# A change to a kernel

A Trainium2 kernel in raw Bass. Each change is traced through the code before it is run; then its result is given, and at the end why.

## The inputs

From the reference program:

~~~python
D_MODEL = 1024
BATCH = 1
SEQ = 512
DEPTH = 1
PLE_DIM = 256
ATTN_HEADS = 8
ATTN_HEAD_DIM = 64
ATTN_WIDTH = ATTN_HEADS * ATTN_HEAD_DIM
Q_BLOCK = 128
CONV_WIDTH = ATTN_WIDTH
CONV_K = 3
N_BRANCH = 2
PEER_HEADS = 8
PEER_NKEYS = 128
PEER_N_EXPERTS = PEER_NKEYS * PEER_NKEYS
PEER_QDIM = 256
PEER_HALF = PEER_QDIM // 2
PEER_TOPK = 16
TOKEN_CHUNK = 128
EPS = 1e-6
IN_SIZES = [ATTN_WIDTH, ATTN_WIDTH, ATTN_WIDTH, ATTN_HEADS,
            CONV_WIDTH, CONV_WIDTH, CONV_WIDTH, D_MODEL, D_MODEL]
IN_TOTAL = sum(IN_SIZES)
IN_SPLITS = np.cumsum(IN_SIZES)[:-1].tolist()
kernel_name = "fox_shortconv_peer_hybrid"
_drawn_inputs = setup_inputs
def setup_inputs(seed: int = 0) -> dict:
    key = jax.random.key(seed)
    ks = jax.random.split(key, 20)
    D = D_MODEL
    f32 = jnp.float32
    nrm = lambda k, shape, s: jax.random.normal(k, shape, f32) * s
    return {
        "x": nrm(ks[0], (BATCH, SEQ, D), 1.0),
        "p": nrm(ks[1], (DEPTH, BATCH, SEQ, PLE_DIM), 1.0),
        "g_mix": 1.0 + nrm(ks[2], (DEPTH, D), 0.02),
        "w_in": nrm(ks[3], (DEPTH, D, IN_TOTAL), D ** -0.5),
        "b_f": jax.random.uniform(ks[4], (DEPTH, ATTN_HEADS), f32, 1.0, 6.0),
        "conv_w": nrm(ks[5], (DEPTH, CONV_K, CONV_WIDTH), CONV_K ** -0.5),
        "w_branch": nrm(ks[6], (DEPTH, N_BRANCH, ATTN_WIDTH, D), ATTN_WIDTH ** -0.5),
        "w_out": nrm(ks[7], (DEPTH, D, D), D ** -0.5),
        "g_ffn": 1.0 + nrm(ks[8], (DEPTH, D), 0.02),
        "w_peer_q": nrm(ks[9], (DEPTH, D, PEER_HEADS, PEER_QDIM), D ** -0.5),
        "peer_k1": nrm(ks[10], (DEPTH, PEER_HEADS, PEER_NKEYS, PEER_HALF), PEER_HALF ** -0.5),
        "peer_k2": nrm(ks[11], (DEPTH, PEER_HEADS, PEER_NKEYS, PEER_HALF), PEER_HALF ** -0.5),
        "peer_u": nrm(ks[12], (DEPTH, PEER_N_EXPERTS, D), D ** -0.5),
        "peer_v": nrm(ks[13], (DEPTH, PEER_N_EXPERTS, D), PEER_HEADS ** -0.5),
        "g_ple": 1.0 + nrm(ks[14], (DEPTH, D), 0.02),
        "w_ple_gate": nrm(ks[15], (DEPTH, D, D), D ** -0.5),
        "w_ple_proj": nrm(ks[16], (DEPTH, PLE_DIM, D), PLE_DIM ** -0.5),
        "g_final": 1.0 + nrm(ks[17], (D,), 0.02),
    }
def setup_inputs(seed=0):
    import zlib
    import numpy as np
    out = dict(_drawn_inputs(seed))
    spreads = {}
    factors = {'g_ple': 42.925, 'g_final': 8.249}
    for name, (base, spread) in spreads.items():
        noise = np.random.default_rng([zlib.crc32(name.encode()), seed]).standard_normal(out[name].shape)
        drawn = base * np.exp(spread * noise) if base else spread * noise
        out[name] = __import__('jax').numpy.asarray(drawn.astype(out[name].dtype))
    for name, factor in factors.items():
        out[name] = (out[name] * factor).astype(out[name].dtype)
    return out
~~~

## The kernel

This version passes the check below. Parts that the changes do not touch are left out, as marked.

~~~python
from contextlib import ExitStack
import concourse.bass as bass
from concourse import mybir
F32 = mybir.dt.float32
F32R = mybir.dt.float32r
BF16 = mybir.dt.bfloat16
U32 = mybir.dt.uint32
ALU = mybir.AluOpType
ACT = mybir.ActivationFunctionType
AX = mybir.AxisListType
P = 128
T = 512
TT = T // P
D = 1024
DC = D // P
HEADS = 8
PAIRS = HEADS // 2
HD = 64
CW = 512
CC = CW // P
TAPS = 3
PH = 8
NK = 128
TOPK = 16
HK = PH * TOPK
EPS = 1e-6
MASKED = -3.0e38
UW = 1024
U_V = 0
U_MIX = U_V + 4
N_MIX = 5 * PAIRS
U_MERGE = U_MIX + N_MIX
N_MERGE = 3 * DC
U_OUT = U_MERGE + N_MERGE
U_PQ = U_OUT + DC
N_PQ = 2 * PH
U_DENSE = U_PQ + N_PQ
GB = 8
GROUPS = NK // GB
EARLY = GROUPS - 1
DENSE = T - P
IN_BUFS = 8
IN_LAG = 4
LEAD = 4
LOW_LAG = 1
POOL_U = 5
PACE = 3.95
TAIL_U = 18
LAST = 4
RING = 8
TILE_ORDER = (1, 2, 3, 0)
BATCH = 16
BATCHES = HK // BATCH
ROWS = 8
ROW_LAG = 5
U_V0 = U_DENSE + NK
U_PLE = U_DENSE + 2 * NK
U_GATE = U_PLE + 3
N_UNITS = U_GATE + DC
END_ORDER = (1, 2, 0, 3)
RAW = 4
SL = 8
MIX = ["q", "k"]
for _i in range(PAIRS):
    MIX += ["C", "x"] + (["q", "k"] if _i < PAIRS - 1 else []) + ["B"]
PAIR_CHUNKS = [36, 36, 40, 32]
AHEAD = 6
def pair_share(pair, s):
    start, n = sum(PAIR_CHUNKS[:pair]), PAIR_CHUNKS[pair]
    ahead = AHEAD if pair == 0 else 0
    def before(s):
        return start if s == 0 else start + ahead + (n - ahead) * s // (2 * TT)
    return range(before(s), before(s + 1))
GT = 32
CH = T // GT
ZERO = 1024
ZEROS = NK * DENSE // ZERO
HEAD_ORDER = [(0, 0), (0, 1), (0, 2), (0, 3), (1, 0), (0, 4), (1, 1), (0, 5), (1, 2), (0, 6)]
HEAD_ORDER += [(2, 0), (1, 3), (0, 7), (2, 1), (1, 4), (2, 2), (1, 5), (2, 3), (1, 6), (2, 4), (1, 7), (2, 5), (2, 6), (2, 7)]
def pace(i):
    return 6 + (i * 4 // 13 if i < 160 else 49 + (i - 160) * 2 // 7)
def picks_at(step):
    return [k for k in range(HK) if (k // 2 if k < BATCH else BATCH // 2 + (k - BATCH) * 7 // 8) == step]
def rows_at(step):
    return [k for k in range(HK) if BATCH // 2 + k * 7 // 8 == step]
def batch_at(step):
    return [b for b in range(BATCHES) if BATCH // 2 + 3 + BATCH * 7 // 8 * b == step]
def low_by_dve(n):
    return n >= U_DENSE + POOL_U + SL
def lows_before(n, by_dve):
    return sum(low_by_dve(k) == by_dve for k in range(n))
EXP_AT = (3, 16, 32, 48)
def peer_block_kernel(nc, xT, pT, stream, w_f, b_f, conv_w, gains, keysT, gate_dram, gelu_dram, outT):
    ctx = ExitStack()
    with ctx:
        def sb(name, shape, dt, where=ctx):
            return where.enter_context(nc.sbuf_tensor(name, shape, dt))
        score_dram = nc.dram_tensor("score_dram", (NK, P, T), F32, kind="Internal").ap()
        gates = nc.dram_tensor("gates", (P, NK, DENSE), F32, kind="Internal").ap()
        def sem(name):
            return ctx.enter_context(nc.semaphore(name))
# ... lines 102 to 108 left out
        wh = sb("wh", [P, SL, UW], F32R)
        wl = sb("wl", [P, SL, UW], F32R)
        ones = sb("ones", [P, P], F32)
        mean_w = sb("mean_w", [P, 1], F32)
        eps = sb("eps", [P, 1], F32)
        factor = sb("factor", [P, TT], F32)
# ... lines 115 to 154 left out
        merged = sb("merged", [P, DC, T], F32, mrg)
        sig_a = sb("sig_a", [P, 2, T], F32, mrg)
        sig_c = sb("sig_c", [P, 2, T], F32, mrg)
        mrg.close()
        mix.close()
        gout = sb("gout", [P, 4, T], F32)
        score_at = sb("score_at", [P, HK], U32)
        row_at = sb("row_at", [P, HK], U32)
        pick_g = sb("pick_g", [P, HK], F32)
        picked = sb("picked", [P, HK], F32)
        pick_w = sb("pick_w", [P, HK], F32)
        ssq2 = sb("ssq2", [P, TT], F32)
        std2 = sb("std2", [P, TT], F32)
        ssq3 = sb("ssq3", [P, 2, TT], F32)
        bias3 = sb("bias3", [P, TT], F32)
        std3 = sb("std3", [P, TT], F32)
        spare = sb("spare", [P, 2 * TT + 1], F32)
        gate_at = sb("gate_at", [P, TT - 1, HK], U32)
        gate_val = sb("gate_val", [P, TT - 1, HK], F32)
        rt = ExitStack()
        zeros = sb("zeros", [P, ZERO], F32, rt)
        rs = ExitStack()
        keys = sb("keys", [P, N_PQ, NK], F32, rs)
        qT = gout[:, 2:4, :]
        scores = sb("scores", [P, 2, TT, NK], F32, rs)
        cand = sb("cand", [P, PH, TOPK, TOPK], F32, rs)
        v12 = sb("v12", [P, TT, N_PQ, TOPK], F32, rs)
        i12 = sb("i12", [P, TT, N_PQ, TOPK], U32, rs)
        i12b = sb("i12b", [P, N_PQ, TOPK], BF16, rs)
        top = sb("top", [P, PH, TOPK], F32, rs)
        topj = sb("topj", [P, PH, TOPK], U32, rs)
        rank = sb("rank", [P, 2, HK], U32, rs)
        rankb = sb("rankb", [P, 2, HK], BF16, rs)
        onehot = sb("onehot", [P, HK, TOPK], BF16, rs)
        gsum = sb("gsum", [P, 2, PH], F32, rs)
        chosen = sb("chosen", [P, 2, 2, HK], F32, rs)
        alone = sb("alone", [P, HK], F32, rs)
        earlier = sb("earlier", [P, HK], F32, rs)
        rs.close()
        rt.close()
        ex = ExitStack()
        gate = sb("gate", [P, IN_BUFS, DENSE], F32, ex)
        score_in = sb("score_in", [P, IN_BUFS, DENSE], F32, ex)
        act_h = sb("act_h", [P, RING, DENSE], F32R, ex)
        act_l = sb("act_l", [P, RING, DENSE], F32R, ex)
        sparse_sum = sb("sparse_sum", [P, D], F32, ex)
        outb = sb("outb", [P, 4, T], F32, ex)
        ex.close()
        pl = ExitStack()
        hf2 = sb("hf2", [P, 2, T], F32, pl)
        sg = sb("sg", [P, 2, T], F32, pl)
        upd = sb("upd", [P, 2, T], F32, pl)
        emb1 = sb("emb1", [P, TT, T], F32, pl)
        squares = sb("squares", [P, D], F32, pl)
        pl.close()
        emb = [gout, emb1]
        normed = [sg[:].rearrange("p a t -> p (a t)"), upd[:].rearrange("p a t -> p (a t)")]
        xt = [sparse_sum[:]] + [x[:, 2 * t:2 * t + 2, :].rearrange("p a t -> p (a t)") for t in range(1, TT)]
        pairs = [ctx.enter_context(nc.psum_tensor(f"pair{b}", [P, D], F32)) for b in range(4)]
        psum = [pairs[b // 2][:, b % 2 * T:(b % 2 + 1) * T] for b in range(8)]
# ... lines 215 to 221 left out
        unit_used = sem("unit_used")
# ... lines 223 to 232 left out
        h_ready = sem("h_ready")
        xh_ready = sem("xh_ready")
        xl_ready = sem("xl_ready")
# ... lines 236 to 260 left out
        wo_out = sem("wo_out")
        pq_out = sem("pq_out")
        sc_ready = sem("sc_ready")
        sc_out = sem("sc_out")
# ... lines 265 to 271 left out
        sc_used = sem("sc_used")
# ... lines 273 to 315 left out
        dve_own = sem("dve_own")
        block = ctx.enter_context(nc.Block())
        def by_act(m):
            return sum(k in "qkC" for k in MIX[:m])
        def by_dve(m):
            return sum(k in "xB" for k in MIX[:m])
        def wait_mix_out(eng, m):
            if MIX[m] in "qkC":
                eng.wait_ge(mix_act, by_act(m) + 1)
            else:
                eng.wait_ge(mix_dve, by_dve(m) + 1)
        def wait_low(eng, n):
            if low_by_dve(n):
                eng.wait_ge(low_own, lows_before(n + 1, True))
            else:
                eng.wait_ge(lo_done, lows_before(n + 1, False))
        @block.sync
        def _(sp):
            def load_x(i):
                sp.dma_start(x[:, 2 * i:2 * i + 2, :], xT[2 * i:2 * i + 2].rearrange("c p t -> p c t")).then_inc(x_in[i], 16)
            def load_block(b):
                if b >= IN_BUFS:
                    sp.wait_ge(w_done, b - IN_BUFS + 1)
                elif b == 0:
                    for r in range(TT - 1):
                        sp.wait_ge(scattered[r], 16 * HK)
                sp.wait_ge(score_kept[b % 4], 16 * (b // 4 + 1))
                sp.dma_start(score_in[:, b % IN_BUFS, :], score_dram[b, :, P:]).then_inc(score_back[b % IN_BUFS], 16)
                sp.dma_start(gate[:, b % IN_BUFS, :], gates[:, b, :]).then_inc(gate_in[b % IN_BUFS], 16)
            gates_flat = gates.rearrange("b a t -> b (a t)")
            def clear_gates(i):
                if i == 0:
                    sp.wait_ge(zero_set, 1)
                sp.dma_start(gates_flat[:, ZERO * i:ZERO * (i + 1)], zeros[:]).then_inc(zero_out, 16)
# ... lines 350 to 381 left out
        def _(pool):
# ... lines 383 to 401 left out
            def low(n):
                if low_by_dve(n):
                    return
                pool.wait_ge(hi_done, n + 1)
                nc.gpsimd.tensor_tensor(wl[:, n % SL, :], raw[:, n % RAW, :], wh[:, n % SL, :].bitcast(F32),
                                        ALU.subtract).then_inc(lo_done, 1)
            gate_list = gates.rearrange("b a t -> (b a t)").unsqueeze(1)
            def scatter(i):
# ... lines 410 to 416 left out
                if i == 0 or pace(i) > pace(i - 1):
                    pool.wait_ge(unit_used, U_DENSE + pace(i))
                k = TOPK * h + i % TOPK
                nc.gpsimd.indirect_dma_start(gate_list, bass.IndirectOffsetOnAxis(ap=gate_at[:, r, k:k + 1], axis=0),
                                             gate_val[:, r, k:k + 1], None).then_inc(scattered[r], 16)
            for n in range(U_PQ + SL):
                low(n)
            pool.wait_ge(unit_used, U_PQ)
            nc.gpsimd.memset(zeros[:], 0.0).then_inc(zero_set, 1)
            for n in range(U_PQ + SL, U_DENSE + SL):
# ... lines 427 to 433 left out
            def pick(k):
                nc.gpsimd.indirect_dma_start(picked[:, k:k + 1], None, score_list,
                                             bass.IndirectOffsetOnAxis(ap=score_at[:, k:k + 1], axis=0)).then_inc(picks_in[k // BATCH], 16)
            def fetch_row(k):
                if k >= ROWS:
                    pool.wait_ge(row_added, k - ROWS + 1)
                nc.gpsimd.indirect_dma_start(rows[:, k % ROWS, :], None, row_list,
                                             bass.IndirectOffsetOnAxis(ap=row_at[:, k:k + 1], axis=0)).then_inc(rows_in[k % ROWS], 16)
            pool.wait_ge(pick_ready, 2)
            pool.wait_ge(unit_used, U_V0)
            for i in range(4):
                pool.wait_ge(score_kept[i], 16 * (NK // 4))
            for step in range(NK):
                if step >= 1:
                    pool.wait_ge(unit_used, U_V0 + step)
                for k in picks_at(step):
                    pick(k)
# ... lines 451 to 453 left out
        def _(pe):
            def three(out, ah, al, bh, bl, start, stop):
                nc.tensor.matmul(out, ah, bh, start=start, stop=False)
                nc.tensor.matmul(out, ah, bl, start=False, stop=False)
                return nc.tensor.matmul(out, al, bh, start=False, stop=stop)
            def w(part, n, c):
                return part[:, n % SL, c * P:(c + 1) * P]
            def project(n, bank, c0=0, c1=DC):
                for c in range(c0, c1):
                    if c == 0:
                        wait_low(pe, n)
                    last = three(psum[bank][:], w(wh, n, c), w(wl, n, c), hh[:, c, :], hl[:, c, :], c == 0, c == DC - 1)
                if c1 == DC:
                    last.then_inc(unit_used, 1)
                return last
            def project_pair(n, bank, chunks_ready, before):
                wait_low(pe, n + 1)
                for c in range(DC):
                    pe.wait_ge(chunks_ready, before + c + 1)
                    for k in range(2):
                        last = three(psum[bank + k][:], w(wh, n + k, c), w(wl, n + k, c), hh[:, c, :], hl[:, c, :],
                                     c == 0, c == DC - 1)
                        if c == DC - 1:
                            last.then_inc(unit_used, 1)
            def norm_sums(k):
                pe.wait_ge(sq_used, DC * (k + 1))
                for tt in range(TT):
                    last = nc.tensor.matmul(psum[6][:, tt:tt + 1], rstd[:, tt * P:(tt + 1) * P], mean_w[:], start=True, stop=True)
                last.then_inc(sum_ready, 1)
            def norm_rows(k):
                for tt in range(TT):
                    cols = slice(tt * P, (tt + 1) * P)
                    pe.wait_ge(diag_ready, TT * k + tt + 1)
                    last = nc.tensor.matmul(psum[7][:, cols], ones[:], rstd[:, cols], start=True, stop=True)
                last.then_inc(row_ready, 1)
            def values(j, part, weights, first, last_part):
                for c in (2 * j, 2 * j + 1):
                    if part is hl:
                        pe.wait_ge(xl_ready, c + 1)
                    elif first:
                        pe.wait_ge(xh_ready, c + 1)
                    for tt in range(TT):
                        last = nc.tensor.matmul(psum[tt][:], part[:, c, tt * P:(tt + 1) * P],
                                                weights[:, U_V + j, (c % 2) * CW:(c % 2 + 1) * CW],
                                                start=first and c == 0, stop=last_part and c == DC - 1)
                return last
            pe.wait_ge(consts2, 6)
            for j in range(4):
# ... lines 502 to 506 left out
                wait_low(pe, U_V + j)
                values(j, hh, wl, False, True).then_inc(unit_used, 1)
                if j == 1:
                    norm_rows(0)
            pe.wait_ge(wf_split, 1)
            for c in range(DC):
                pe.wait_ge(h_ready, c + 1)
                last = three(psum[6][0:HEADS, :], wf_h[:, c, :], wf_l[:, c, :], hh[:, c, :], hl[:, c, :], c == 0, c == DC - 1)
            last.then_inc(f_ready, 1)
# ... lines 516 to 528 left out
            def rows(e):
                return slice(0, HD + 2) if e == 0 else slice(0, P)
            def transposes(g):
                e, qi = (g // TT) % 2, g % TT
                pe.wait_ge(probs_ready, g + 1)
                if g >= 1:
                    pe.wait_ge(pT_out, g)
                for kj in range(qi + 1):
                    last = nc.tensor.transpose(psum[5][:, kj * P:(kj + 1) * P], probs[g % 3][:, kj * P:(kj + 1) * P], ident[:])
                last.then_inc(pT_ready, 1)
            def values(g):
                pair, e, qi = g // (2 * TT), (g // TT) % 2, g % TT
                pe.wait_ge(pT_out, g + 1)
                if g % (2 * TT) == 0 and pair >= 2:
                    pe.wait_ge(pair_out, pair - 1)
                head = 2 * pair + e
                for kj in range(qi + 1):
                    last = nc.tensor.matmul(psum[6 + pair % 2][HD * e:HD * (e + 1), qi * P:(qi + 1) * P],
                                            v_sb[:, kj, head * HD:(head + 1) * HD], probsT[:, kj * P:(kj + 1) * P],
                                            start=kj == 0, stop=kj == qi)
                last.then_inc(pv_done, 1)
            for pair in range(PAIRS):
                for s in range(2 * TT):
# ... lines 552 to 558 left out
                    if s == 0:
                        pe.wait_ge(aug_in[pair % 2], 64 * (pair // 2 + 1))
                        wait_mix_out(pe, 5 * pair if pair else 1)
                    if g >= 2:
                        pe.wait_ge(exp_done, g - 1)
# ... lines 564 to 579 left out
            for dc in range(DC):
                n, b = U_MERGE + 3 * dc, 4 * (dc % 2)
                if dc >= 2:
                    pe.wait_ge(mg_out, dc - 1)
                if dc >= 1:
                    project(n, b)
                    project(n + 1, b + 1)
                wait_low(pe, n + 2)
                if dc == 0:
                    pe.wait_ge(exp_done, 2 * TT * PAIRS)
                for br, bh, bl in ((1, conv_h, conv_l), (0, attn_h, attn_l)):
                    if dc == 0 and br == 0:
                        pe.wait_ge(pair_out, PAIRS)
                    for c in range(CC):
                        last = three(psum[b + 2 + br][:], w(wh, n + 2, br * CC + c), w(wl, n + 2, br * CC + c),
                                     bh[:, c, :], bl[:, c, :], c == 0, c == CC - 1)
                last.then_inc(unit_used, 1)
            pe.wait_ge(mg_out, DC - 1)
            project_pair(U_OUT, 0, ml_ready, 0)
            for dc in range(2, DC):
                if dc >= 4:
                    pe.wait_ge(wo_out, dc - 3)
                project(U_OUT + dc, dc % 4)
            norm_sums(1)
            norm_rows(1)
            def score(n):
                pe.wait_ge(pq_out, n + 1)
                if n == 0:
                    pe.wait_ge(keys_in, 16)
                if n >= 2:
                    pe.wait_ge(sc_out, n - 1)
                for tt in range(TT):
                    last = nc.tensor.matmul(psum[2 + n % 2][:, tt * NK:(tt + 1) * NK], qT[:, n % 2, tt * P:(tt + 1) * P],
                                            keys[:, n, :], start=True, stop=True)
                last.then_inc(sc_ready, 1)
            pe.wait_ge(wo_out, DC)
            project_pair(U_PQ, 0, h_ready, DC)
            score(0)
            for n in range(2, N_PQ):
                pe.wait_ge(pq_out, n - 1)
                project(U_PQ + n, n % 2)
                score(n - 1)
            score(N_PQ - 1)
            def score_chunk(u, c, which):
                if c == 0 and which == 0:
                    if u < 2:
                        pe.wait_ge(pq_out, N_PQ)
                    else:
                        pe.wait_ge(early_done, u - 1)
                    wait_low(pe, U_DENSE + u)
                weights, halves = ((wh, hh), (wh, hl), (wl, hh))[which]
                last = nc.tensor.matmul(psum[u % 2][:], w(weights, U_DENSE + u, c), halves[:, c, :],
                                        start=c == 0 and which == 0, stop=c == DC - 1 and which == 2)
                if c == DC - 1 and which == 2:
                    last.then_inc(unit_used, 1)
            pe.wait_ge(sc_out, N_PQ)
            def turn_x(tile, pair):
                for c in range(DC):
                    last = nc.tensor.matmul(pairs[pair][:, c * P:(c + 1) * P], x[:, c, tile * P:(tile + 1) * P], ident[:],
                                            start=c % 4 == 0, stop=tile == 0 and c % 4 == 3)
                return last
            for u in range(NK):
                for c in range(DC):
# ... lines 643 to 650 left out
            def block_values(b, tile):
                at = slice((tile - 1) * P, tile * P)
                for half in range(2):
                    cols = slice(half * T, (half + 1) * T)
                    last = three(pairs[tile][:, cols], act_h[:, b % RING, at], act_l[:, b % RING, at],
                                 wh[:, (U_V0 + b) % SL, cols], wl[:, (U_V0 + b) % SL, cols], False, b == NK - 1)
                return last
            for b in range(NK - LAST):
                wait_low(pe, U_V0 + b)
                pe.wait_ge(wsplit, b + 1)
                for tile in range(1, TT):
# ... lines 662 to 664 left out
                    last = block_values(b, tile)
                last.then_inc(unit_used, 1)
            def turn(rows, pair, done, right=None):
                for c in range(DC):
                    if c == 4 and right is not None:
                        pe.wait_ge(right3, right)
                    last = nc.tensor.transpose(pairs[pair][:, c * P:(c + 1) * P], rows[:, c * P:(c + 1) * P], ident[:])
                    if c % 4 == 3:
                        last.then_inc(done, 1)
            def turn2(i):
                pe.wait_ge(normed2, i + 1)
                if i >= 2:
                    pe.wait_ge(hf2_ready, 2 * (i - 1))
                elif i == 0:
                    pe.wait_ge(wsplit, NK)
                turn(normed[i % 2], i % 2, turned2)
            for tile in range(1, TT):
                for b in range(NK - LAST, NK):
# ... lines 683 to 686 left out
                    if tile == TT - 1:
                        last.then_inc(unit_used, 1)
                    elif b == NK - 1:
                        last.then_inc(v_done, 1)
# ... lines 691 to 695 left out
            def weights(part, n, parts, k, order):
                return part[:, n % SL, :].rearrange(order, j=4, k=parts)[:, k]
            def embedding(half, tile):
                i = TT * half + tile
                if i >= 2:
                    pe.wait_ge(emb_out, i - 1)
                bank = psum[4 + i % 2].rearrange("p (j w) -> p j w", j=4)
                for k in range(2):
                    at = slice(k * T + tile * P, k * T + (tile + 1) * P)
                    n = U_PLE + 1 + half
                    last = three(bank, wh[:, U_PLE % SL, at], wl[:, U_PLE % SL, at],
                                 weights(wh, n, 2, k, "p (j k w) -> p k j w"), weights(wl, n, 2, k, "p (j k w) -> p k j w"),
                                 k == 0, k == 1)
                last.then_inc(emb_ready, 1)
# ... lines 710 to 733 left out
            def turn3(i):
                pe.wait_ge(left3, i + 1)
                if i >= 2:
                    pe.wait_ge(out_ready, 2 * (i - 1))
                turn(xt[END_ORDER[i]], i % 2, turned3, 1 if i == TT - 1 else None)
# ... lines 739 to 747 left out
        def _(act):
# ... lines 749 to 751 left out
            def high(n):
                act.wait_ge(raw_in[n % RAW], 16 * (n // RAW + 1))
                nc.scalar.activation(wh[:, n % SL, :], raw[:, n % RAW, :], ACT.Copy).then_inc(hi_done, 1)
            def next_high(n):
                if n + SL < N_UNITS:
                    act.wait_ge(unit_used, n + 1)
                    high(n + SL)
            def square(k, c):
                if c >= 2:
                    act.wait_ge(sq_used, DC * k + c - 1)
                nc.scalar.activation(psum[4 + c % 2], x[:, c, :], ACT.Square).then_inc(sq_ready, 1)
            def root(k):
                act.wait_ge(sum_ready, k + 1)
                nc.scalar.activation(factor[:], psum[6][:, 0:TT], ACT.Sqrt, bias=eps[:]).then_inc(std_ready, 1)
            def normed_high(k, c):
                act.wait_ge(hf_ready, DC * k + c + 1)
                nc.scalar.activation(hh[:, c, :], psum[4 + c % 2], ACT.Copy).then_inc(hh_ready, 1)
            def plain_high(k, high_part, c):
                nc.scalar.activation(high_part[:, c, :], x[:, c, :], ACT.Copy, scale=gain[:, k, c:c + 1]).then_inc(xh_ready, 1)
            act.wait_ge(consts, 6)
            nc.scalar.activation(spare[:, 0:1], eps[:], ACT.Sqrt)
# ... lines 773 to 791 left out
            for c in range(DC):
                if c == 6:
                    act.wait_ge(unit_used, U_V + 4)
                    for tt in range(TT):
                        last = nc.scalar.activation(v_sb[:, tt, :], psum[tt][:], ACT.Copy, scale=factor[:, tt:tt + 1])
                    last.then_inc(v_out, 1)
                elif c % 2 == 0:
                    act.wait_ge(unit_used, U_V + c // 2 + 1)
                normed_high(0, c)
                if c < 4:
# ... lines 802 to 805 left out
            act.wait_ge(f_ready, 1)
            nc.scalar.activation(f_row[:], psum[6][0:HEADS, :], ACT.Copy).then_inc(f_out, 1)
            act.wait_ge(f_abs, 1)
            nc.scalar.activation(fe[:], fa[:], ACT.Exp, scale=-1.0).then_inc(f_exp, 1)
            act.wait_ge(f_exp, 1)
            nc.scalar.activation(fa[:], fe[:], ACT.Ln, bias=ones[:, 0:1]).then_inc(f_ln, 1)
            def gate_rows(pair):
                if pair == 0:
                    act.wait_ge(cum_out, 2)
                if pair >= 2:
                    act.wait_ge(logits_ready, 2 * TT * (pair - 1))
                for e, (rq, rk) in enumerate(((HD, HD + 1), (0, 1))):
                    h = 2 * pair + e
                    act.dma_start(qa[rq:rq + 1, pair % 2, e, :], cum[h:h + 1, :]).then_inc(aug_in[pair % 2], 16)
                    act.dma_start(ka[rk:rk + 1, pair % 2, e, :], ncum[h:h + 1, :]).then_inc(aug_in[pair % 2], 16)
            def mix_out(m):
                act.wait_ge(unit_used, U_MIX + m + 1)
                kind = MIX[m]
                pair = (m + 3) // 5 if kind in "qk" else (m - 2) // 5
                if kind == "C":
                    if pair >= 1:
                        act.wait_ge(mix_dve, 2 * pair - 1)
                    nc.scalar.activation(c_in, psum[m % 3][:], ACT.Copy).then_inc(mix_act, 1)
                    return
                dst = qa if kind == "q" else ka
# ... lines 831 to 845 left out
            def probs_out(g):
                act.wait_ge(pT_ready, g + 1)
                if g >= 1:
                    act.wait_ge(pv_done, g)
                qi = g % TT
                nc.scalar.activation(probsT[:, 0:(qi + 1) * P], psum[5][:, 0:(qi + 1) * P], ACT.Copy).then_inc(pT_out, 1)
            for pair in range(PAIRS):
                for s in range(2 * TT):
# ... lines 854 to 873 left out
            for dc in range(DC):
                b = 4 * (dc % 2)
                for k, buf in enumerate((sig_a, sig_c)):
                    act.wait_ge(unit_used, U_MERGE + 3 * dc + k + 1)
                    if dc >= 2:
                        act.wait_ge(mg_out, dc - 1)
                    elif dc == 0:
                        act.wait_ge(pv_done, 2 * TT * PAIRS)
                        act.wait_ge(mix_dve, by_dve(len(MIX)))
                    nc.scalar.activation(buf[:, dc % 2, :], psum[b + k][:], ACT.Sigmoid).then_inc(sig_done, 1)
                    next_high(U_MERGE + 3 * dc + k)
                if dc < DC - 1:
                    next_high(U_MERGE + 3 * dc + 2)
            for c in range(DC):
                if c == 0:
                    act.wait_ge(unit_used, U_OUT - 1)
                elif c == DC - 1:
                    next_high(U_OUT - 1)
                act.wait_ge(mg_out, c + 1)
                nc.scalar.activation(hh[:, c, :], merged[:, c, :], ACT.Copy).then_inc(mh_ready, 1)
            act.dma_start(keys[:], keysT).then_inc(keys_in, 16)
            for c in range(DC):
                act.wait_ge(wo_out, c + 1)
                square(1, c)
                if c < DC - 1:
                    next_high(U_OUT + c)
            root(1)
            for c in range(DC):
                normed_high(1, c)
            next_high(U_OUT + DC - 1)
            def score_out(n):
                act.wait_ge(sc_ready, n + 1)
                if n >= 2:
                    act.wait_ge(sc_used, n - 1)
                nc.scalar.activation(scores[:, n % 2], psum[2 + n % 2][:].rearrange("p (t n) -> p t n", t=TT),
                                     ACT.Copy).then_inc(sc_out, 1)
            for n in range(N_PQ):
                act.wait_ge(unit_used, U_PQ + n + 1)
                if n >= 2:
                    act.wait_ge(sc_ready, n - 1)
                nc.scalar.activation(qT[:, n % 2, :], psum[n % 2][:], ACT.Copy).then_inc(pq_out, 1)
                next_high(U_PQ + n)
                if n >= 1:
                    score_out(n - 1)
            score_out(N_PQ - 1)
            def scores_out(u):
                act.wait_ge(unit_used, U_DENSE + u + 1)
                if u >= 4:
                    act.wait_ge(score_kept[u % 4], 16 * (u // 4))
                nc.scalar.activation(gout[:, u % 4, :], psum[u % 2][:], ACT.Copy).then_inc(early_done, 1)
                next_high(U_DENSE + u)
                act.wait_ge(early_done, u + 1)
                act.dma_start(score_dram[u], gout[:, u % 4, :]).then_inc(score_kept[u % 4], 16)
            def act_bank(b):
                return psum[6 + b % 2 if b < LEAD else b % 2][:, 0:DENSE]
            def gelu(b):
                if b >= NK:
                    return
                act.wait_ge(score_back[b % IN_BUFS], 16 * (b // IN_BUFS + 1))
                if b == LEAD:
                    act.wait_ge(early_done, NK)
                elif 2 <= b < LEAD or b > LEAD + 1:
                    act.wait_ge(wsplit, b - 1)
                nc.scalar.activation(act_bank(b), score_in[:, b % IN_BUFS, :], ACT.Gelu).then_inc(gelu_done, 1)
            def high_act(b):
                if b >= NK:
                    return
                act.wait_ge(w_done, b + 1)
                if b >= RING:
                    act.wait_ge(unit_used, U_V0 + b - RING + 1)
                nc.scalar.activation(act_h[:, b % RING, :], act_bank(b), ACT.Copy).then_inc(wcopy, 1)
            for u in range(NK):
                for r in range(TT):
# ... lines 947 to 950 left out
                if u == NK - TAIL_U + 2:
                    act.wait_ge(x_turned, 1)
                    nc.scalar.activation(sparse_sum[:], pairs[2][:], ACT.Copy).then_inc(sum_copied, 1)
                step = u - NK
                if step >= -LEAD:
# ... lines 956 to 969 left out
            def std_of(tile):
                if tile == 0:
                    act.wait_ge(row_added, HK)
                else:
                    act.wait_ge(x_copied, tile)
                    act.wait_ge(squared2, tile)
                nc.scalar.activation(squares[:], xt[tile], ACT.Square, accum_out=ssq2[:, tile:tile + 1]).then_inc(squared2, 1)
                act.wait_ge(squared2, tile + 1)
                nc.scalar.activation(std2[:, tile:tile + 1], ssq2[:, tile:tile + 1], ACT.Sqrt, bias=eps[:],
                                     scale=1.0 / D).then_inc(std2_ready, 1)
            def high2(i):
                cols = slice(END_ORDER[i] * P, (END_ORDER[i] + 1) * P)
                for half in range(2):
                    act.wait_ge(hf2_ready, 2 * i + half + 1)
                    nc.scalar.activation(hh[:, 4 * half:4 * (half + 1), cols],
                                         hf2[:, half, :].rearrange("p (c t) -> p c t", c=4), ACT.Copy).then_inc(hh2_ready, 1)
            def embeddings(half, tiles):
                for tile in tiles:
                    i = TT * half + tile
                    act.wait_ge(emb_ready, i + 1)
                    nc.scalar.activation(emb[half][:, tile, :], psum[4 + i % 2], ACT.Copy).then_inc(emb_out, 1)
            std_of(0)
            for n in range(U_PLE - SL, U_PLE - LAST):
# ... lines 993 to 1010 left out
            def std3_of(i):
                act.wait_ge(squared3, TT + i + 1)
                nc.scalar.activation(std3[:, i:i + 1], ssq3[:, 1, i:i + 1], ACT.Sqrt, bias=bias3[:, i:i + 1],
                                     scale=1.0 / D).then_inc(std3_ready, 1)
            for step in range(2 * TT):
                half, i = divmod(step, TT)
# ... lines 1017 to 1035 left out
            right = xt[END_ORDER[TT - 1]][:, T:D]
            nc.scalar.activation(right, right, ACT.Copy, scale=std3[:, TT - 1:TT]).then_inc(right3, 1)
        @block.vector
        def _(dve):
            chain = [0]
            def mark(ins):
                chain[0] += 1
                ins.then_inc(dve_own, 1)
            def link(ins):
                mark(ins)
                dve.wait_ge(dve_own, chain[0])
            def add_square(k, c):
                dve.wait_ge(sq_ready, DC * k + c + 1)
                if c == 0:
                    nc.vector.tensor_copy(rstd[:], psum[4]).then_inc(sq_used, 1)
                else:
                    dve.wait_ge(sq_used, DC * k + c)
                    nc.vector.tensor_tensor(rstd[:], psum[4 + c % 2], rstd[:], ALU.add).then_inc(sq_used, 1)
            def norm(k):
                dve.wait_ge(std_ready, k + 1)
                link(nc.vector.reciprocal(factor[:], factor[:]))
                for tt in range(TT):
                    nc.vector.tensor_scalar(rstd[:, tt * P:(tt + 1) * P], ident[:], factor[:, tt:tt + 1], None,
                                            ALU.mult).then_inc(diag_ready, 1)
                dve.wait_ge(row_ready, k + 1)
                for c in range(DC + 1):
                    if c < DC:
                        if c >= 2:
                            dve.wait_ge(h_ready, DC * k + c - 1)
                        nc.vector.scalar_tensor_tensor(out=psum[4 + c % 2], in0=x[:, c, :], scalar=gain[:, k, c:c + 1],
                                                       in1=psum[7][:], op0=ALU.mult, op1=ALU.mult).then_inc(hf_ready, 1)
                    if c >= 1:
                        dve.wait_ge(hf_ready, DC * k + c)
                        dve.wait_ge(hh_ready, DC * k + c)
                        nc.vector.tensor_tensor(hl[:, c - 1, :], psum[4 + (c - 1) % 2], hh[:, c - 1, :].bitcast(F32),
                                                ALU.subtract).then_inc(h_ready, 1)
            def plain_low(k, high_part, low_part, c):
                dve.wait_ge(xh_ready, DC * k + c + 1)
                nc.vector.scalar_tensor_tensor(out=low_part[:, c, :], in0=x[:, c, :], scalar=gain[:, k, c:c + 1],
                                               in1=high_part[:, c, :].bitcast(F32), op0=ALU.mult,
                                               op1=ALU.subtract).then_inc(xl_ready, 1)
            for i in range(2):
                plain_low(0, hh, hl, 2 * i)
# ... lines 1079 to 1108 left out
            def mix_out(m):
                kind, pair = MIX[m], (m - 2) // 5
                dve.wait_ge(unit_used, U_MIX + m + 1)
                if kind == "x":
                    dve.wait_ge(mix_act, by_act(m))
# ... lines 1114 to 1124 left out
            def pair_done(pair):
                dve.wait_ge(pv_done, 2 * TT * (pair + 1))
                bank = psum[6 + pair % 2]
                link(nc.vector.tensor_copy(attn_h[:, pair, :], bank[:]))
                nc.vector.tensor_tensor(attn_l[:, pair, :], bank[:], attn_h[:, pair, :].bitcast(F32),
                                        ALU.subtract).then_inc(pair_out, 1)
# ... lines 1131 to 1150 left out
            pair_done(PAIRS - 1)
            def split_merged(c):
                dve.wait_ge(mg_out, c + 1)
                dve.wait_ge(mh_ready, c + 1)
                nc.vector.tensor_tensor(hl[:, c, :], merged[:, c, :], hh[:, c, :].bitcast(F32), ALU.subtract).then_inc(ml_ready, 1)
            for dc in range(DC):
                b = 4 * (dc % 2)
                if dc == DC - 1:
                    for c in range(DC - 1):
                        split_merged(c)
                dve.wait_ge(unit_used, U_MERGE + 3 * dc + 3)
                dve.wait_ge(sig_done, 2 * dc + 2)
                mark(nc.vector.tensor_tensor(sig_a[:, dc % 2, :], psum[b + 2][:], sig_a[:, dc % 2, :], ALU.mult))
                link(nc.vector.tensor_tensor(sig_c[:, dc % 2, :], psum[b + 3][:], sig_c[:, dc % 2, :], ALU.mult))
                nc.vector.tensor_tensor(merged[:, dc, :], sig_a[:, dc % 2, :], sig_c[:, dc % 2, :], ALU.add).then_inc(mg_out, 1)
            split_merged(DC - 1)
            for dc in range(DC):
                dve.wait_ge(unit_used, U_OUT + dc + 1)
                nc.vector.tensor_tensor(x[:, dc, :], psum[dc % 4][:], x[:, dc, :], ALU.add).then_inc(wo_out, 1)
                if dc >= 1:
                    add_square(1, dc - 1)
            add_square(1, DC - 1)
            norm(1)
            def low(n):
                dve.wait_ge(hi_done, n + 1)
                nc.vector.tensor_tensor(wl[:, n % SL, :], raw[:, n % RAW, :], wh[:, n % SL, :].bitcast(F32),
                                        ALU.subtract).then_inc(low_own, 1)
            routed = [0.0]
            low_due = [U_DENSE + POOL_U + SL]
            def beside(us):
                routed[0] += us
                if routed[0] >= PACE:
                    routed[0] -= PACE
                    low(low_due[0])
                    low_due[0] += 1
            def best(rows, us=0.0):
                own = [0] * len(rows)
                for step in range(5):
                    for k, (values, vals, idx) in enumerate(rows):
                        if step:
                            dve.wait_ge(dve_own, own[k])
                        half = slice(0, 8) if step < 3 else slice(8, 16)
                        if step in (0, 3):
                            mark(nc.vector.max(vals[:, half], values))
# ... lines 1195 to 1200 left out
            for n in range(N_PQ):
                dve.wait_ge(sc_out, n + 1)
                best([(scores[:, n % 2, tt, :], v12[:, tt, n, :], i12[:, tt, n, :]) for tt in range(TT)])
                dve.wait_ge(dve_own, chain[0])
                nc.vector.memset(gsum[:, 0, 0:1], 0.0).then_inc(sc_used, 1)
            for r, tt in enumerate(TILE_ORDER):
                vv = v12[:, tt].rearrange("p (h s) k -> p h s k", s=2)
# ... lines 1208 to 1249 left out
                link(nc.vector.tensor_scalar(gate_at[:, r, :], picked[:], float(DENSE), token[:, tt - 1:tt], ALU.mult, ALU.add))
                nc.vector.tensor_copy(gate_val[:, r, 0:TOPK], alone[:, 0:TOPK]).then_inc(gates_ready, 1)
                for h in range(1, PH):
                    n, own = TOPK * h, slice(TOPK * h, TOPK * (h + 1))
# ... lines 1254 to 1263 left out
            def act_bank(b):
                return psum[6 + b % 2 if b < LEAD else b % 2][:, 0:DENSE]
            def weigh(b):
                if b >= NK:
                    return
                dve.wait_ge(gelu_done, b + 1)
                dve.wait_ge(gate_in[b % IN_BUFS], 16 * (b // IN_BUFS + 1))
                bank = act_bank(b)
                nc.vector.tensor_tensor(bank, bank, gate[:, b % IN_BUFS, :], ALU.mult).then_inc(w_done, 1)
            def low_act(b):
                if b >= NK:
                    return
                dve.wait_ge(wcopy, b + 1)
                nc.vector.tensor_tensor(act_l[:, b % RING, :], act_bank(b), act_h[:, b % RING, :].bitcast(F32),
                                        ALU.subtract).then_inc(wsplit, 1)
            def add_row(k):
                dve.wait_ge(rows_in[k % ROWS], 16 * (k // ROWS + 1))
                if k == 0:
                    dve.wait_ge(sum_copied, 1)
                else:
                    dve.wait_ge(row_added, k)
                nc.vector.scalar_tensor_tensor(out=sparse_sum[:], in0=rows[:, k % ROWS, :], scalar=pick_w[:, k:k + 1],
                                               in1=sparse_sum[:], op0=ALU.mult, op1=ALU.add).then_inc(row_added, 1)
# ... lines 1287 to 1305 left out
            def copy_x(tile):
                if tile == TT - 1:
                    dve.wait_ge(unit_used, U_PLE)
                else:
                    dve.wait_ge(v_done, tile)
                nc.vector.tensor_copy(xt[tile], pairs[tile][:]).then_inc(x_copied, 1)
            def scale2(i):
                tile = END_ORDER[i]
                dve.wait_ge(std2_ready, tile + 1)
                link(nc.vector.reciprocal(std2[:, tile:tile + 1], std2[:, tile:tile + 1]))
                if i >= 2:
                    dve.wait_ge(turned2, 2 * (i - 1))
                nc.vector.tensor_scalar(normed[i % 2], xt[tile], std2[:, tile:tile + 1], None, ALU.mult).then_inc(normed2, 1)
            def gained(bank, k, half):
                return (bank.rearrange("p (c t) -> p c t", c=4),
                        gain[:, k, 4 * half:4 * (half + 1)].unsqueeze(2).to_broadcast([P, 4, P]))
            def gain2(i):
                for half in range(2):
                    dve.wait_ge(turned2, 2 * i + half + 1)
                    if i >= 1:
                        dve.wait_ge(hl2_ready, 2 * (i - 1) + half + 1)
                    bank, g = gained(psum[2 * (i % 2) + half], 2, half)
                    nc.vector.tensor_tensor(hf2[:, half, :].rearrange("p (c t) -> p c t", c=4), bank, g, ALU.mult).then_inc(hf2_ready, 1)
            def split2(i):
                cols = slice(END_ORDER[i] * P, (END_ORDER[i] + 1) * P)
                for half in range(2):
                    dve.wait_ge(hh2_ready, 2 * i + half + 1)
                    high = hh[:, 4 * half:4 * (half + 1), cols].bitcast(F32)
                    nc.vector.tensor_tensor(hl[:, 4 * half:4 * (half + 1), cols], hf2[:, half, :].rearrange("p (c t) -> p c t", c=4),
                                            high, ALU.subtract).then_inc(hl2_ready, 1)
# ... lines 1336 to 1356 left out
            def scale3(i):
                dve.wait_ge(std3_ready, i + 1)
                nc.vector.reciprocal(std3[:, i:i + 1], std3[:, i:i + 1]).then_inc(rstd3_ready, 1)
                dve.wait_ge(rstd3_ready, i + 1)
                part = xt[END_ORDER[i]][:, 0:T] if i == TT - 1 else xt[END_ORDER[i]]
                nc.vector.tensor_scalar(part, part, std3[:, i:i + 1], None, ALU.mult).then_inc(left3, 1)
            def out(i):
                for half in range(2):
                    k = 2 * i + half
                    dve.wait_ge(turned3, k + 1)
                    if k >= 4:
                        dve.wait_ge(stored[k % 4], 16)
                    bank, g = gained(psum[2 * (i % 2) + half], 3, half)
                    nc.vector.tensor_tensor(outb[:, k % 4, :].rearrange("p (c t) -> p c t", c=4), bank, g, ALU.mult).then_inc(out_ready, 1)
# ... lines 1371 to 1395 left out
    def tiles(w):
        k, n = w.shape
        return w.reshape(k // P, P, n // P, P).transpose(2, 1, 0, 3).reshape(n // P, P, -1)
# ... lines 1399 to 1408 left out
    for dc in range(DC):
# ... lines 1410 to 1425 left out
def kernel(**inputs):
# ... lines 1427 to 1444 left out
    args = {n: nc.dram_tensor(n, v.shape, mybir.dt.from_np(v.dtype), kind="ExternalInput").ap() for n, v in arrays.items()}
    gate_dram = nc.dram_tensor("gate_dram", (CH, P, NK, GT), F32, kind="Internal").ap()
    gelu_dram = nc.dram_tensor("gelu_dram", (GB * EARLY, P, T), F32, kind="Internal").ap()
    outT = nc.dram_tensor("outT", (DC, P, T), F32, kind="ExternalOutput").ap()
# ... lines 1449 to 1452 left out
~~~

## The check

Each version is built for the chip and then run in the instruction-level simulator with its race detector on. The run must end, and the outputs must be finite and agree with the reference within bounds. A version can fail by a data race, a semaphore race, a deadlock, NaN or inf, wrong values, a read of memory that it has not written, or a refusal by the build. The simulator fills memory that was never written with NaN and refuses most reads of bytes that still belong to an earlier tile.

## Change 1, to the kernel above

~~~diff
--- before.py
+++ after.py
@@ -34,6 +34,7 @@
 U_OUT = U_MERGE + N_MERGE
 U_PQ = U_OUT + DC
 N_PQ = 2 * PH
+PLAIN_PQ = 3
 U_DENSE = U_PQ + N_PQ
 GB = 8
 GROUPS = NK // GB
@@ -173,20 +174,24 @@
         gate_val = sb("gate_val", [P, TT - 1, HK], F32)
         rt = ExitStack()
         zeros = sb("zeros", [P, ZERO], F32, rt)
+        keys = sb("keys", [P, N_PQ, NK], F32, rt)
+        qT = gout[:, 2:4, :]
+        scores = sb("scores", [P, 2, TT, NK], F32, rt)
+        v12 = sb("v12", [P, TT, N_PQ, TOPK], F32, rt)
+        i12 = sb("i12", [P, TT, N_PQ, TOPK], U32, rt)
+        gsum = sb("gsum", [P, 2, PH], F32, rt)
+        plain = ExitStack()
+        xh = sb("xh", [P, DC, T], F32R, plain)
+        xl = sb("xl", [P, DC, T], F32R, plain)
+        plain.close()
         rs = ExitStack()
-        keys = sb("keys", [P, N_PQ, NK], F32, rs)
-        qT = gout[:, 2:4, :]
-        scores = sb("scores", [P, 2, TT, NK], F32, rs)
         cand = sb("cand", [P, PH, TOPK, TOPK], F32, rs)
-        v12 = sb("v12", [P, TT, N_PQ, TOPK], F32, rs)
-        i12 = sb("i12", [P, TT, N_PQ, TOPK], U32, rs)
         i12b = sb("i12b", [P, N_PQ, TOPK], BF16, rs)
         top = sb("top", [P, PH, TOPK], F32, rs)
         topj = sb("topj", [P, PH, TOPK], U32, rs)
         rank = sb("rank", [P, 2, HK], U32, rs)
         rankb = sb("rankb", [P, 2, HK], BF16, rs)
         onehot = sb("onehot", [P, HK, TOPK], BF16, rs)
-        gsum = sb("gsum", [P, 2, PH], F32, rs)
         chosen = sb("chosen", [P, 2, 2, HK], F32, rs)
         alone = sb("alone", [P, HK], F32, rs)
         earlier = sb("earlier", [P, HK], F32, rs)
@@ -600,8 +605,14 @@
                 if dc >= 4:
                     pe.wait_ge(wo_out, dc - 3)
                 project(U_OUT + dc, dc % 4)
-            norm_sums(1)
-            norm_rows(1)
+            def plain_query(n, c0, c1):
+                for c in range(c0, c1):
+                    if n == 0:
+                        pe.wait_ge(xl_ready, DC + c + 1)
+                    last = three(psum[n % 2][:], w(wh, U_PQ + n, c), w(wl, U_PQ + n, c), xh[:, c, :], xl[:, c, :],
+                                 c == 0, c == DC - 1)
+                if c1 == DC:
+                    last.then_inc(unit_used, 1)
             def score(n):
                 pe.wait_ge(pq_out, n + 1)
                 if n == 0:
@@ -612,13 +623,25 @@
                     last = nc.tensor.matmul(psum[2 + n % 2][:, tt * NK:(tt + 1) * NK], qT[:, n % 2, tt * P:(tt + 1) * P],
                                             keys[:, n, :], start=True, stop=True)
                 last.then_inc(sc_ready, 1)
-            pe.wait_ge(wo_out, DC)
-            project_pair(U_PQ, 0, h_ready, DC)
-            score(0)
-            for n in range(2, N_PQ):
-                pe.wait_ge(pq_out, n - 1)
-                project(U_PQ + n, n % 2)
-                score(n - 1)
+            pe.wait_ge(wo_out, DC - 2)
+            for n in range(N_PQ):
+                if n < PLAIN_PQ:
+                    if n >= 2:
+                        pe.wait_ge(pq_out, n - 1)
+                    wait_low(pe, U_PQ + n)
+                    plain_query(n, 0, 5)
+                    if n == 0:
+                        norm_sums(1)
+                    plain_query(n, 5, DC)
+                    if n == 0:
+                        norm_rows(1)
+                else:
+                    pe.wait_ge(pq_out, n - 1)
+                    if n == PLAIN_PQ:
+                        pe.wait_ge(h_ready, 2 * DC)
+                    project(U_PQ + n, n % 2)
+                if n >= 1:
+                    score(n - 1)
             score(N_PQ - 1)
             def score_chunk(u, c, which):
                 if c == 0 and which == 0:
@@ -892,29 +915,45 @@
                 act.wait_ge(mg_out, c + 1)
                 nc.scalar.activation(hh[:, c, :], merged[:, c, :], ACT.Copy).then_inc(mh_ready, 1)
             act.dma_start(keys[:], keysT).then_inc(keys_in, 16)
+            nc.scalar.activation(spare[:, 0:1], eps[:], ACT.Sqrt)
             for c in range(DC):
                 act.wait_ge(wo_out, c + 1)
                 square(1, c)
+                plain_high(1, xh, c)
                 if c < DC - 1:
                     next_high(U_OUT + c)
             root(1)
-            for c in range(DC):
-                normed_high(1, c)
-            next_high(U_OUT + DC - 1)
             def score_out(n):
                 act.wait_ge(sc_ready, n + 1)
                 if n >= 2:
                     act.wait_ge(sc_used, n - 1)
+                if n < PLAIN_PQ:
+                    for tt in range(TT):
+                        last = nc.scalar.activation(scores[:, n % 2, tt, :], psum[2 + n % 2][:, tt * NK:(tt + 1) * NK], ACT.Copy,
+                                                    scale=factor[:, tt:tt + 1])
+                    last.then_inc(sc_out, 1)
+                    return
                 nc.scalar.activation(scores[:, n % 2], psum[2 + n % 2][:].rearrange("p (t n) -> p t n", t=TT),
                                      ACT.Copy).then_inc(sc_out, 1)
-            for n in range(N_PQ):
+            def query_out(n):
                 act.wait_ge(unit_used, U_PQ + n + 1)
                 if n >= 2:
                     act.wait_ge(sc_ready, n - 1)
                 nc.scalar.activation(qT[:, n % 2, :], psum[n % 2][:], ACT.Copy).then_inc(pq_out, 1)
+            query_out(0)
+            for c in range(DC):
+                normed_high(1, c)
+                if c == 3:
+                    query_out(1)
+                elif c == 5:
+                    next_high(U_OUT + DC - 1)
+            next_high(U_PQ)
+            score_out(0)
+            next_high(U_PQ + 1)
+            for n in range(2, N_PQ):
+                query_out(n)
                 next_high(U_PQ + n)
-                if n >= 1:
-                    score_out(n - 1)
+                score_out(n - 1)
             score_out(N_PQ - 1)
             def scores_out(u):
                 act.wait_ge(unit_used, U_DENSE + u + 1)
@@ -1169,7 +1208,9 @@
                 nc.vector.tensor_tensor(x[:, dc, :], psum[dc % 4][:], x[:, dc, :], ALU.add).then_inc(wo_out, 1)
                 if dc >= 1:
                     add_square(1, dc - 1)
+                    plain_low(1, xh, xl, dc - 1)
             add_square(1, DC - 1)
+            plain_low(1, xh, xl, DC - 1)
             norm(1)
             def low(n):
                 dve.wait_ge(hi_done, n + 1)
~~~

### Trace

1. The diff, in order.
   - `PLAIN_PQ = 3` is new.
   - `keys`, `scores`, `v12`, `i12` and `gsum` move from `rs` to `rt`. `xh` and `xl` (F32R, 16 KiB per partition each) get a closed stack `plain`, and `rs` then starts at the same offset.
   - PE: `norm_sums(1)`, `norm_rows(1)` and `project_pair(U_PQ, ...)` give way to `plain_query` for units 0 to 2. It uses banks 0/1, `xl_ready` and `unit_used`, with the norm matmuls in between.
   - ACT: a Sqrt into `spare[:, 0:1]`, `plain_high(1, xh, c)`, scaled `score_out` for n < 3, and `query_out` interleaved with `normed_high`.
   - DVE: `plain_low(1, xh, xl, ...)` after each `add_square`.

2. Space. From the `rt` base: zeros 4 KiB, keys 8, scores 4, v12 4, i12 4 and gsum 64 B make about 24 KiB. `xh` and `xl` bring it to about 56 KiB. The `ex` stack from the same base takes gate 12, score_in 12, act_h 12, act_l 12, sparse_sum 4 and outb 8, which is 60 KiB. The new peak stays below one that already fits. Each stack closes in reverse order of opening.

3. Does the first write of `xh` hit bytes still in use by `merged`, the sigmoids or the branch operands? `plain_high(1, xh, 0)` follows `act.wait_ge(wo_out, c + 1)`, value 1. That increment follows the DVE wait on `unit_used` U_OUT+1. PE gives it only after `project_pair(U_OUT, 0, ml_ready, 0)` has waited for `ml_ready` 8, so every `split_merged` has read `merged`. PE reads of `attn_h` and `conv_h` precede the last `mg_out`. Closed for those tensors. `xl` is written later still.

4. Does the region later collide? `cand`, `i12b`, `onehot` and their neighbours share bytes with `xh`. The routing code follows `best` for n = 15, which waits for `sc_out` 16. The last `xh` read is `plain_query(2, ...)`, before `score(2)`. `v12`, `i12` and `scores` no longer share with `xh`, which matters because `best` for n = 0 may run while PE still reads `xh` for unit 2. The layout keeps them apart.

5. Who fills `xh` and `xl`, and under which counts? The first normalisation gives 8 increments of each of `xh_ready` and `xl_ready`, as the PE waits `c + 1` up to 8 in the first `values` imply. For k = 1, DVE waits for `xh_ready` 8+c+1 and PE for `xl_ready` `DC + c + 1`: 9 first, 13 at c = 4, 16 last. Each has one producer. Units 1 and 2 have no such wait, but PE has already met 16 in unit 0.

6. Same-engine read after write on DVE: `plain_low(1, xh, xl, dc - 1)` reads `x[:, dc-1, :]`, written by DVE. The VectorE page of the Trainium skill says that queue order alone does not make such a read safe. Here the wait `xh_ready` 8+dc is met only by ACT after `wo_out` dc, an increment of that very write. For c = 7 the chain is `wo_out` 8, `xh_ready` 16. Closed by semaphores.

7. ACT/DVE loop for a cycle. At c = 0 ACT squares, then writes `xh[:,0]`. DVE at dc = 1 writes `x[:,1]` (`wo_out` 2), then waits for `sq_ready` 9 and `xh_ready` 9. At c = 2 ACT needs `sq_used` 9, given at dc = 1. At c = 7 it needs `sq_used` 14, which is `add_square(1, 5)` at dc = 6. `next_high(U_OUT+c)` needs only PE, whose projections wait for `wo_out` dc-3. No cycle.

8. Banks at the switch. `pe.wait_ge(wo_out, DC - 2)` is 6, so wo units 4 and 5 (banks 0 and 1) are evacuated and `plain_query` may write them. Banks 2 and 3 hold units 6 and 7. `score(0)` into bank 2 waits for `pq_out` 1, which ACT gives after its `wo_out` 8. `score(1)` into bank 3 is later. Bank 0 is refilled for n = 2 after `pq_out` 1 and bank 1 for n = 3 after `pq_out` 2.

9. Does `norm_sums(1)` break the open group in bank 0? It writes `psum[6]`, and `norm_rows` writes `psum[7]`. The PSUM page says that a start clears the written bits only of its own bank, so chunks 5 to 7 still add onto chunks 0 to 4 in bank 0.

10. The middle handshake. PE: chunks 0-4, then `sq_used` 16, `sum_ready` 2, chunks 5-7, `unit_used` U_PQ+1, then diagonals. ACT: `root(1)` at `sum_ready` 2, then `query_out(0)` at U_PQ+1, which PE reaches without further ACT work because `xh_ready` 16 came before `root`. DVE: `plain_low` c = 7, then `std_ready` 2 and `diag_ready`, so PE gives `row_ready` 2 and goes to unit 1.

11. ACT then runs `normed_high` c = 0 to 3. DVE's chunk 3 needs `h_ready` 10, which needs `hh_ready` 10, already given. `query_out(1)` waits for U_PQ+2, and PE reaches that after `norm_rows` with unit 1 loaded by `next_high(U_OUT+1)`. PE then does `score(0)` on `pq_out` 1, unit 2, and `score(1)` on `pq_out` 2. At n = 3 it waits for `h_ready` 16, supplied by the remaining `normed_high` calls and DVE. ACT's next waits are U_OUT+8, U_PQ+1 and `sc_ready` 1, all met before PE blocks there. No cycle appears.

12. Weight slots. The highs still issue in order: U_OUT+7 (unit U_PQ+7), U_PQ, U_PQ+1, U_PQ+2. None is skipped or doubled, so `hi_done` counts hold. PE units 0 to 2 each have `wait_low`. The raw stream's own waits are left out, and its consumption order is unchanged.

13. `query_out` and `score_out`. `query_out(2)` waits for `sc_ready` 1 before overwriting `qT[:, 0]`, and `query_out(3)` for 2. `score_out(2)` waits for `sc_used` 1 before reusing `scores[:, 0]`. The four scaled copies signal on the last one, and ACT is strict FIFO. At n = 15 the loop and the trailing `score_out(N_PQ - 1)` match PE's.

14. Is `factor` the reciprocal when `score_out(0)` reads it? DVE's `link(reciprocal)` waits for its own completion before any `hf_ready`, and ACT has passed `hf_ready` 16. PSUM partitions of `score` are the tokens of tile tt, the same tokens as in `factor[:, tt:tt+1]`. A query is linear in `x * gain`, and `gain[:, 1]` is the index `norm(1)` uses, so scaling the scores gives the same values. Nothing printed rewrites `factor` later.

15. WAR on `hh` and `hl`: the norm writes them for k = 1 while PE reads `xh` and `xl`. The U_OUT readers finished before `wo_out` 8. Closed.

16. The added Sqrt writes `spare[:, 0:1]`, whose bytes lie about 10.7 KiB above the `mix` base. Could they belong to `merged`, still read by `split_merged(7)`? The `keys` DMA just before it would race too if `merged` covered about 17.8 to 25.8 KiB, so a 16 KiB `merged` over `spare` would have to start within the first 2 KiB. `mix` is open below it, though its list is left out. The branch operands are finished by `mg_out` 8. This is a small remaining doubt. The output is never read, and `eps` is constant.

17. Operand legality: ACT Copy with a per-partition fp32 scale from PSUM to SBUF, and `scalar_tensor_tensor` with SBUF inputs only, are forms already in use. An F32R pair feeds F32R matmuls.

18. Weighing: no printed line leads to a fault. The riskiest new access is the ACT write of `xh` over the recycled mix and merge bytes, closed by `project_pair(U_OUT, 0, ml_ready, 0)` leading to `wo_out` 1. Next is the `factor` read, closed by `hf_ready`. The hidden placement under `spare` leaves a small risk of a race. The forecast is that the version passes.

Verdict before the run: it passes the check (chance of passing: 86 in 100).

### Result

The version passed the check.

## Why change 1 passed

A near version failed with a data race:

~~~text
RaceCondition: Single-core race (core 0)
WRITE(gsum) without proper synchronization with prior op READ(xh) which is PE instruction #1660, but this WRITE is only synchronized with PE instructions through #1636.
Prior Instruction I-5779 :  PE Matmult out=[dt.float32@pair0_set:[[1024, 128], [1, 512]]] in=[dt.float32r@xh_set+3584:[[4096, 128], [1, 512]], dt.float32r@wl_set+2944:[[8192, 128], [1, 128]]] start_tensor_calc=False stop_tensor_calc=True tile_size=(128, 128) tile_position=(0, 0)  update:S[unit_used]++1
Current Instruction I-16218 : DVE Memset wait:S[dve_own]>=133 out=[dt.float32@gsum_set:[[16, 128], [1, 1]]] mode=Const constant=0  update:S[sc_used]++1
~~~

From that version to this one:

~~~diff
--- before.py
+++ after.py
@@ -180,4 +180,5 @@
         v12 = sb("v12", [P, TT, N_PQ, TOPK], F32, rt)
         i12 = sb("i12", [P, TT, N_PQ, TOPK], U32, rt)
+        gsum = sb("gsum", [P, 2, PH], F32, rt)
         plain = ExitStack()
         xh = sb("xh", [P, DC, T], F32R, plain)
@@ -192,5 +193,4 @@
         rankb = sb("rankb", [P, 2, HK], BF16, rs)
         onehot = sb("onehot", [P, HK, TOPK], BF16, rs)
-        gsum = sb("gsum", [P, 2, PH], F32, rs)
         chosen = sb("chosen", [P, 2, 2, HK], F32, rs)
         alone = sb("alone", [P, HK], F32, rs)
~~~

The easiest place to break is the reuse of `xh`'s bytes by `rs`. The stack `plain` is closed before `rs` opens, so `rs` tensors start where `xh` starts. Most of them are written only after the 16 `best` rounds. `gsum` is different: the first round ends with `nc.vector.memset(gsum[:, 0, 0:1], 0.0).then_inc(sc_used, 1)`. That round waits only for `sc_out` 1, hence for `score(0)`. PE issues unit 2 after `score(0)`, and unit 2 still reads `xh`.

The near version kept `gsum` in `rs`. Unpadded, 15360 bytes of tensors precede it, inside chunk 7 of `xh` (14336 to 16384). The message names that chunk: `xh_set+3584` is 7 x 512. `wl_set+2944` is slot 2, chunk 7, which is unit U_PQ+2 = 58. The memset was ordered only through PE #1636. Matmuls 1637 to 1660 are the 24 of unit 2.

Here `gsum = sb("gsum", [P, 2, PH], F32, rt)` stands before `xh`, so the bytes are separate. `scores`, `v12` and `i12`, which the early rounds use, lie in `rt` too. The rule, from the code and the message, is that a tensor written before `xh`'s last reader has finished may not share its bytes unless a wait orders the two.

On a chip. No chip run of this version is shown, and a pass in the simulator leaves that open.

The trace in hindsight. The forecast was right, but the steps miss the risk that the near version met. Step 4 decided it: it saw that `best` for n = 0 may run while PE reads `xh` for unit 2, and cleared `v12`, `i12` and `scores`. It never followed the `gsum` memset in that same round, nor does step 18 rank it.

Step 7: "needs only PE" is false. `high` also waits for `raw_in`. Step 11's list of ACT's next waits leaves out that wait too, and the `hf_ready` waits of the remaining `normed_high` calls.

Step 16: "about 10.7 KiB" counts 10848 bytes unpadded, 10.6 KiB, if `gout` starts at the `mix` base. Step 16: "17.8 to 25.8 KiB" for `keys` is 17.7 to 25.7, if `gout` starts at the `mix` base.

Steps 12 and 16 leaned on left-out lines. The pass settles both in the simulator only: no race at `spare` or `keys`, and no raw-stream deadlock.

To carry over. When a new buffer is laid under tensors of a later phase, list every write to each of those tensors, including a dummy memset that only carries a semaphore, and check that on each engine the earliest one waits for the last read of the buffer by every engine that reads it.
